# A change to a kernel

A Trainium2 kernel in Tile. Each change is traced through the code before it is run; then its result is given, and at the end why.

## The inputs

From the reference program:

~~~python
D_MODEL = 1024
BATCH = 1
SEQ = 256
DEPTH = 2
GRID_W = 64
CTX_LEN = 256
RW_HEADS = 6
RW_HEAD_DIM = 64
RW_WIDTH = 384
RW_DECAY_LORA = 64
RW_AAA_LORA = 64
RW_GATE_LORA = 128
RW_GN_EPS = 64e-5
S5_GROUPS = 16
S5_GROUP_CH = 16
S5_WIDTH = 256
S5_STATE = 64
S5_DT_MIN = 1e-3
S5_DT_MAX = 1e-1
ML_HEADS = 4
ML_HEAD_DIM = 96
ML_WIDTH = 384
ML_CHUNK = 64
ML_EPS = 1e-5
D_FF = 2816
N_BRANCH = 3
N_MOD = 9
LN_EPS = 1e-5
DEEPNORM_ALPHA = (2.0 * DEPTH) ** 0.25
DEEPNORM_BETA = (8.0 * DEPTH) ** -0.25
CONV_COLS = 3 * RW_WIDTH + 2 * ML_WIDTH
IN_SPLITS = (CONV_COLS, ML_WIDTH, ML_WIDTH, 4 * ML_HEADS, S5_WIDTH, RW_DECAY_LORA, RW_AAA_LORA, RW_GATE_LORA, N_BRANCH * D_MODEL)
IN_WIDTH = CONV_COLS + 2 * ML_WIDTH + 4 * ML_HEADS + S5_WIDTH + RW_DECAY_LORA + RW_AAA_LORA + RW_GATE_LORA + N_BRANCH * D_MODEL
kernel_name = 'hybrid_rwkv7_s5_mlstm_prefix_dit'
~~~

The reference program's inputs, by name, type and shape:

~~~text
x: float32 [1, 256, 1024]
c: float32 [1, 1024]
ctx: float32 [1, 256, 1024]
c_ctx: float32 [1024]
ada_w: float32 [2, 1024, 9216]
ada_b: float32 [2, 9216]
ln_g: float32 [2, 3, 1024]
ln_b: float32 [2, 3, 1024]
ffn_w_gate: float32 [2, 2, 1024, 2816]
ffn_w_up: float32 [2, 2, 1024, 2816]
ffn_w_down: float32 [2, 2, 2816, 1024]
w_in: float32 [2, 1024, 6288]
conv_w: float32 [2, 3, 3, 1920]
rw_w0: float32 [2, 2, 384]
rw_w_up: float32 [2, 2, 64, 384]
rw_a0: float32 [2, 2, 384]
rw_a_up: float32 [2, 2, 64, 384]
rw_g_up: float32 [2, 128, 384]
rw_k_k: float32 [2, 384]
rw_k_a: float32 [2, 384]
rw_r_k: float32 [2, 6, 64]
rw_gn_g: float32 [2, 384]
rw_gn_b: float32 [2, 384]
s5_a_re: float32 [2, 2, 16, 64]
s5_a_im: float32 [2, 2, 16, 64]
s5_log_dt: float32 [2, 2, 16]
s5_b_re: float32 [2, 2, 16, 64, 16]
s5_b_im: float32 [2, 2, 16, 64, 16]
s5_c_re: float32 [2, 2, 16, 16, 64]
s5_c_im: float32 [2, 2, 16, 16, 64]
s5_d: float32 [2, 256]
s5_glu_w: float32 [2, 256, 256]
s5_glu_b: float32 [2, 256]
ml_gate_b: float32 [2, 2, 2, 4]
ml_norm_g: float32 [2, 384]
up_rw: float32 [2, 384, 1024]
up_s5: float32 [2, 256, 1024]
up_ml: float32 [2, 384, 1024]
br_gate_b: float32 [2, 3072]
w_out: float32 [2, 1024, 1024]
~~~

## The kernel

This version passes the check below. Parts that the changes do not touch are left out, as marked.

~~~python
import numpy as np
import concourse.bass as bass
import concourse.tile as tile
from concourse import mybir
F32 = mybir.dt.float32
F32R = mybir.dt.float32r
AF = mybir.ActivationFunctionType
OP = mybir.AluOpType
AX = mybir.AxisListType.X
PSUM = bass.MemoryType.PSUM
DRAM = bass.MemoryType.DRAM
ALPHA = 4.0 ** 0.25
# ... lines 13 to 47 left out
def layout(i):
    i = {k: np.asarray(v) for k, v in i.items()}
# ... lines 50 to 117 left out
FILL = (
# ... lines 119 to 123 left out
class Net:
    def __init__(self, tc, I, out, dump=None):
        self.tc, self.nc, self.I, self.out = tc, tc.nc, I, out
# ... lines 127 to 139 left out
    def split(self, x, hi, lo, eng=None):
        nc = self.nc
        nc.scalar.activation(hi, x, AF.Copy)
# ... lines 143 to 174 left out
    def small(self, name="mx"):
        return self.pp.tile([128, 512], F32, name=name, tag="mx", bufs=self.pbufs[1])
    def prep(self, name):
        return self.pp.tile([128, 512], F32, name=name, tag="mp", bufs=self.pbufs[2])
    def rsqrt(self, x):
        self.nc.gpsimd.tensor_tensor(x, x, self.mhalf[:, :x.free_size()], op=OP.pow)
    def spread(self, out, col):
        c = col.to_broadcast([128, 128]) if col.free_size() == 1 else col
# ... lines 183 to 192 left out
    def load_silu_c(self, pool):
        nc = self.nc
        self.sc = pool.tile([128, 2, 1024], F32, name="sc", tag="sc", bufs=1)
        nc.scalar.dma_start(self.sc.rearrange("p v k -> p (v k)"), self.I["cv"].rearrange("v k -> (v k)").unsqueeze(0).to_broadcast([128, 2048]))
        nc.scalar.activation(self.sc, self.sc, AF.Silu)
    def ada_first(self, pool, c):
# ... lines 199 to 207 left out
        ps = self.small("ada")
# ... lines 209 to 216 left out
        def rest():
            r = pool.tile([128, 512], F32, name="adar", tag="adar", bufs=1)
            nc.vector.tensor_copy(r, ps)
            pt = self.small("adat")
# ... lines 221 to 238 left out
    def pivot(self):
        nc = self.nc
        pm = self.small("piv")
# ... lines 242 to 244 left out
    def norm_add(self, pool, py, m, v, gate):
        w = slice(256 * v, 256 * v + 256)
        self.nc.vector.scalar_tensor_tensor(self.t[:, m, w], py, gate, self.t[:, m, w], op0=OP.mult, op1=OP.add)
    def norm_sum(self, pool, m, v):
        nc = self.nc
        w = slice(256 * v, 256 * v + 256)
# ... lines 251 to 265 left out
    def norm_stats(self, pool, v):
# ... lines 267 to 269 left out
        pb = self.small("lnb")
# ... lines 271 to 284 left out
    def norm_end(self, pool, l, j, v, nxt, stats):
        nc = self.nc
        V, A = nc.vector, nc.scalar
        w = slice(256 * v, 256 * v + 256)
# ... lines 289 to 291 left out
        if nxt is None:
            for k in range(8):
                x = self.t[:, k, w]
                V.tensor_tensor(x, x, mean, op=OP.subtract)
                V.tensor_tensor(x, x, rstd, op=OP.mult)
                A.activation(x, x, AF.Identity, scale=lng[:, k:k + 1], bias=lnb[:, k:k + 1])
# ... lines 298 to 300 left out
        gs, bs = (pool.tile([128, 8], F32, name=n, tag=n, bufs=2) for n in ("gs", "bs"))
        ga = self.gap.tile([128, 16], F32, name="ga", tag="ga", bufs=2)
        nc.gpsimd.tensor_scalar(gs[:, 0:8], self.m(ln_, v, sc), 1.0, 1.0, op0=OP.add, op1=OP.mult)
        nc.gpsimd.tensor_tensor(bs[:, 0:8], gs[:, 0:8], lnb, op=OP.mult)
        nc.gpsimd.tensor_tensor(bs[:, 0:8], bs[:, 0:8], self.m(ln_, v, sh), op=OP.add)
        nc.gpsimd.tensor_tensor(gs[:, 0:8], gs[:, 0:8], lng, op=OP.mult)
        nc.gpsimd.tensor_scalar(ga[:, 0:8], lng, ALPHA, 0.0, op0=OP.mult, op1=OP.add)
        nc.gpsimd.tensor_scalar(ga[:, 8:16], lnb, self.nlb[:, 3 * l + j:3 * l + j + 1], ALPHA, op0=OP.add, op1=OP.mult)
        for k in range(8):
            x = self.t[:, k, w]
            V.tensor_tensor(x, x, mean, op=OP.subtract)
            V.tensor_tensor(x, x, rstd, op=OP.mult)
            u = pool.tile([128, 256], F32, name="lnu", tag="lnu", bufs=3)
            A.activation(u, x, AF.Identity, scale=gs[:, k:k + 1], bias=bs[:, k:k + 1])
# ... lines 315 to 330 left out
    def ffn(self, pool, l, j, vecs, gate, nxt, slots, ahead=None, rest=None):
        nc = self.nc
        tok = (256 * vecs[0], 512)
        both = len(vecs) == 2
# ... lines 335 to 337 left out
        def gate_up(f, W, r):
            a, b = r
            U = self.U(a, b)
            pg = self.dense("pg")
            self.mm3(pg[:, :b - a], W[0], U, K8)
            pu = self.dense("pu")
            self.mm3(pu[:, :b - a], W[1], U, K8)
            glu(f, r, pg, pu)
        def glu(f, r, pg, pu):
            a, b = r
            s = pool.tile([128, 512], F32, name="s", tag="tmp", bufs=3)
            nc.scalar.activation(s[:, a:b], pg[:, :b - a], AF.Silu)
            nc.vector.tensor_tensor(s[:, a:b], s[:, a:b], pu[:, :b - a], op=OP.mult)
# ... lines 351 to 354 left out
        def down(m, W, f0, f1, vs):
            a, b = 256 * vs[0], 256 * vs[-1] + 256
            py = self.dense("py")
            self.mm3(py[:, :b - a], W, lambda part, f: H[f][part][:, a:b], [(f - f0, f) for f in range(f0, f1)])
            for v in vs:
                self.norm_add(pool, py[:, 256 * v - a:256 * v - a + 256], m, v, hg[:, v, m:m + 1])
                if f1 == 22:
                    self.norm_sum(pool, m, v)
        for f0, f1 in ((0, 8), (8, 16), (16, 22)):
            f = f0
            if rest and f0 == 0:
                with self.pool("first") as ip:
                    then = self.ada_first(ip, 0)
                    W = [load(0)]
                    pp = [[self.dense(n) for n in ("pg", "pu")] for f in (0, 1)]
# ... lines 370 to 441 left out
    def s5_small(self, pool, l):
        nc, tt = self.nc, self.nc.vector.tensor_tensor
        ts = nc.vector.tensor_scalar
        T = lambda n: pool.tile([128, 16], F32, name=n, tag="s5" + n, bufs=1)
# ... lines 446 to 452 left out
        ts(lr, are, -1e-4, None, op0=OP.min)
        tt(th, aim, dt, op=OP.mult)
        tt(e, lr, dt, op=OP.mult)
# ... lines 456 to 458 left out
        tt(m4, rm, rm, op=OP.mult)
        tt(m4, m4, m4, op=OP.mult)
        ts(k, th, 1 / TWO_PI, MAGIC, op0=OP.mult, op1=OP.add)
        ts(k, k, -MAGIC, None, op0=OP.add)
# ... lines 463 to 488 left out
        ts(a, pw[:, 0, :, 1], -1.0, None, op0=OP.add)
        b = pw[:, 1, :, 1]
        tt(d, lr, lr, op=OP.mult)
        tt(e, aim, aim, op=OP.mult)
        tt(d, d, e, op=OP.add)
        nc.vector.reciprocal(d, d)
        tt(cr, a, lr, op=OP.mult)
        tt(e, b, aim, op=OP.mult)
        tt(cr, cr, e, op=OP.add)
        tt(cr, cr, d, op=OP.mult)
        tt(ci, b, lr, op=OP.mult)
        tt(e, a, aim, op=OP.mult)
        tt(ci, ci, e, op=OP.subtract)
        tt(ci, ci, d, op=OP.mult)
# ... lines 503 to 511 left out
        for q, (src, f) in enumerate(((0, 1.0), (0, -1.0), (1, -1.0))):
            ts(lc[:, q, 0], pw[:, src, 0:8, 1:5], f, None, op0=OP.mult)
            ts(lc[:, q, 1], pw[:, src, 8:16, 4:0:-1], f, None, op0=OP.mult)
        return ph[1], lb, lc, d8
    def s5_prep(self, pool, l, small, ada):
        ext = pool.tile([128, 2, 20, 32], F32, name="s5ext", tag="s5ext", bufs=1)
        self.nc.vector.memset(ext[:, :, 4:10], 0.0)
        ph, lb, lc, d8 = small
# ... lines 520 to 525 left out
        def double(t, n, m):
# ... lines 527 to 529 left out
            cn, sn = (t[:, r, :, n - 1:n].to_broadcast([128, 16, m]) for r in range(2))
# ... lines 531 to 554 left out
    def s5_pair(self, pool, l, i, ph, lb, lc, d8, ext):
        nc = self.nc
        st = {}
        T = lambda n, shape: pool.tile(shape, F32, name=n, tag=n, bufs=1)
        v2 = lambda x: x.rearrange("p (d i) k -> p d i k", d=2)[:, :, i]
        def angles():
# ... lines 561 to 566 left out
            lo = [v2(ph[0][:, r]).unsqueeze(2).to_broadcast(F) for r in range(2)]
            hi = [v2(ph[1][:, r]).unsqueeze(3).to_broadcast(F) for r in range(2)]
            for r, (x, y, op) in enumerate(((0, 1, OP.subtract), (1, 0, OP.add))):
                nc.scalar.activation(t[:, r, :, 0:16], v2(ph[0][:, r]), AF.Copy)
# ... lines 571 to 573 left out
        def tables():
            t = T("s5tab", [128, 4, 2, 128])
            z = lambda x: x.rearrange("p (s c) -> p s c", s=2)
            for q, (r, f) in enumerate(((0, 1.0), (1, -1.0), (1, 1.0), (1, -1.0))):
                nc.scalar.activation(t[:, q, 0], st["e"][:, r, 0], AF.Copy, scale=f)
                nc.scalar.activation(z(t[:, q, 1]), z(st["e"][:, r, 1])[:, :, ::-1], AF.Copy, scale=f)
# ... lines 580 to 585 left out
        w4 = lambda x: x.unsqueeze(3).to_broadcast(F)
        b4 = lambda x: x.unsqueeze(2).to_broadcast(F)
# ... lines 588 to 608 left out
        def turn():
            ps = self.small("s5s")
# ... lines 611 to 615 left out
            nc.scalar.activation(st["m"][:, 128:640], ps, AF.Copy)
        def within():
# ... lines 618 to 620 left out
            ps = self.small("s5k")
# ... lines 622 to 624 left out
            nc.scalar.activation(dg, ident[:, 96:128], AF.Copy, scale=d8[:, i:i + 1])
# ... lines 626 to 630 left out
            for s in range(4):
                for t in range(4):
                    q = 32 * (3 + s - t if t >= s else s - t)
                    nc.scalar.activation(st["m"][32 * s:32 * s + 32, 32 * t:32 * t + 32], ps[q:q + 32, 0:32] if t >= s else ps[q:q + 32, 32:64], AF.Copy)
            nc.scalar.dma_start(self.s5t[l][i][:, 0:1152], st["m"])
        return load, stack, lambda: (turn(), within()), angles, tables
    def exp_small(self, pool, out, x):
        ts, tt = self.nc.vector.tensor_scalar, self.nc.vector.tensor_tensor
# ... lines 639 to 641 left out
        ts(y, x, 88.0, -87.0, op0=OP.min, op1=OP.max)
        ts(n, y, 1.0 / LN2, MAGIC, op0=OP.mult, op1=OP.add)
        ts(n, n, -MAGIC, None, op0=OP.add)
        for c in (0.693359375, LN2 - 0.693359375):
            self.nc.vector.scalar_tensor_tensor(y, n, -c, y, op0=OP.mult, op1=OP.add)
        ts(p, y, 1.0 / 5040, 1.0 / 720, op0=OP.mult, op1=OP.add)
        for c in (1.0 / 120, 1.0 / 24, 1.0 / 6, 0.5, 1.0, 1.0):
            tt(p, p, y, op=OP.mult)
            ts(p, p, c, None, op0=OP.add)
        ts(n, n, 127.0, 8388608.0, op0=OP.add, op1=OP.mult)
        self.nc.vector.tensor_copy(i, n)
        tt(out, p, i.bitcast(F32), op=OP.mult)
    def sincos(self, e, sn, cs, x, t):
        A = self.nc.scalar
        e.tensor_scalar(x, x, PI_DN, -PI_DN, op0=OP.min, op1=OP.max)
        A.activation(sn, x, AF.Sin)
        A.activation(t, x, AF.Sin, scale=0.5)
# ... lines 659 to 678 left out
    def win(self, l, i, a=0, b=512, W=None, room=None):
        W = W or self.wtile(self.I["win"][l, i])
        ps = (room or self.dense)("pz")
        self.mm3(ps[:, :b - a], W, self.U(a, b), self.K8)
        return ps[:, :b - a]
    def win_halves(self, l, i, a, b=512):
        ps = self.dense("pz")
# ... lines 686 to 692 left out
    def mixer(self, l, pool):
        nc = self.nc
        A, G = nc.scalar, nc.gpsimd
# ... lines 696 to 720 left out
        def evac(i, ps):
            x = stage.tile([128, 512 - a0], F32, name="sg", tag="st", bufs=2)
            A.activation(x, ps, AF.Tanh, scale=0.5, bias=half[:, i:i + 1])
            A.dma_start(self.gates[i][:, a0:], x)
        rest = list(range(24))
        def products(ahead):
# ... lines 727 to 752 left out
            for g, i in enumerate(rest):
                ps = self.dense("pz")[:, :n]
# ... lines 755 to 761 left out
            for m in range(8):
                acc = self.um[:, m]
                for q in (1, 2):
                    sg = self.rp.tile([128, 256], F32, name="usg", tag="usg", bufs=2)
                    nc.sync.dma_start(sg, self.gates[8 * q + m][:, a0:])
                    pu = self.dense("pup")[:, :n]
                    yield from mm(pu, i, U, True, True)
                    i += 1
                    o = acc if q == 1 else sg
                    nc.vector.scalar_tensor_tensor(o, sg, 1.0, pu, op0=OP.add, op1=OP.mult)
                nc.vector.tensor_tensor(acc, acc, sg, op=OP.add)
        def take(i, ps, a, b):
            if i < 9:
                w = self.P("conv", 9, 9 * i)
                x = zp.tile([128, 512], F32, name="cz", tag="cz", bufs=3)
                A.activation(x[:, a:b], ps, AF.Copy)
                A.activation(z[i][:, a:b], ps, AF.Copy, scale=w[:, 4:5])
                self.conv(x, 128, w, z[i], range(a // 256, b // 256))
            elif i == 9:
                A.activation(wa[0][0:64, a:b], ps[0:64], AF.Tanh)
                A.activation(wa[1][64:128, a:b], ps[64:128], AF.Copy)
            elif i == 10:
                A.activation(gd[:, a:b], ps, AF.Tanh, scale=0.5)
                G.tensor_scalar(gd[:, a:b], gd[:, a:b], 1.0, 1.0, op0=OP.add, op1=OP.mult)
            elif i < 13:
                for q in range(4):
                    for t in range(4):
                        o = us[32 * t:32 * t + 32, 4 * (i - 11) + q, a // 4:b // 4]
                        (nc.vector.tensor_copy if t == 3 else lambda o, x: A.activation(o, x, AF.Copy))(o, ps[32 * q:32 * q + 32, t::4])
            else:
                x = stage.tile([128, 512], F32, name="st", tag="st", bufs=2)
                A.activation(x[:, a:b], ps, AF.Copy)
                A.dma_start(zml[i - 13 if i < 19 else 6][:, a:b], x[:, a:b])
        with self.pool(f"ml{l}") as mp:
            with self.pool(f"s5w{l}") as sw:
                us = sw.tile([128, 8, 128], F32, name="s5us")
                W = [self.nextw(self.I["win"][l, i]) for i in (11, 12)]
                for v in range(2):
                    for i, w in zip((11, 12), W):
                        a, b = 256 * v, 256 * v + 256
                        take(i, self.win(l, i, a, b, w, self.prep if v else None), a, b)
# ... lines 803 to 806 left out
            for y in range(2):
                tts = range(2, 4) if last and y else range(4)
                for t2 in (tts[:2], tts[2:]):
# ... lines 810 to 822 left out
                    for t in t2:
                        x = stage.tile([128, 512], F32, name="st", tag="st", bufs=2)
                        if y == 0:
                            A.activation(x[:, :384], pv[t][:, :384], AF.Copy)
                        else:
                            A.activation(x[:, :384], pv[t][:, :384], AF.Tanh, scale=0.5)
                        A.dma_start(zvo[:, y, t, :], x[:, :384])
            qk = [mp.tile([96, 512], F32, name=f"qk{i}") for i in range(8)]
            for i in range(8):
# ... lines 832 to 837 left out
                A.activation(o[:, a:], x[:, a:], AF.Copy, scale=w[:96, 4:5])
                self.conv(x, 96, w, o, st)
                th = mp.tile([128, 512], F32, name="th", tag="kw")[:96]
                A.activation(th[:, a:], o[:, a:], AF.Tanh, scale=0.5)
# ... lines 842 to 859 left out
        with self.pool(f"sb{l}", "right") as stage, self.pool(f"rw{l}") as rp:
            self.rp = rp
            if last:
                self.branches(rp, "am", 12, 256, 0)
            more = products(4)
            next(more)
            def filler(n):
                for _ in range(n):
                    next(more, None)
            self.rwkv(l, rp, z, wa, gd, outs, filler)
    def mlstm(self, l, pool, qk, zvo, pg, outs):
        nc = self.nc
        V, A, G, T = nc.vector, nc.scalar, nc.gpsimd, nc.tensor
        tt, ts = V.tensor_tensor, V.tensor_scalar
# ... lines 874 to 876 left out
        V.memset(vt[:, :, :, 96:97], 1.0)
# ... lines 878 to 882 left out
        for n in ("F", "a", "M", "bc", "iw"):
            rows[n] = pool.tile([R, 512], F32, name="g" + n)
            if n != "F":
                V.memset(rows[n], 0.0)
        F, a, M, bc, iw = rows.values()
        I, lf, m, em = a, F, bc, bc
        one = pool.tile([R, 256], F32, name="gone")
        V.memset(one, 1.0)
        V.memset(F, 0.0)
        bI = pool.tile([R, 1], F32, name="glbi")
        V.memset(bI, 0.0)
        for d in range(2):
            nc.sync.dma_start(F[32 * d:32 * d + 4, :], pg[32 * d:32 * d + 4, :])
            nc.sync.dma_start(I[32 * d:32 * d + 4, :], pg[64 + 32 * d:68 + 32 * d, :])
            nc.sync.dma_start(bI[32 * d:32 * d + 4], self.I["pm"][l][64 + 32 * d:68 + 32 * d, PM["glb"]:PM["glb"] + 1])
        A.activation(F, F, AF.Identity, bias=self.P("glb")[0:R])
        A.activation(I, I, AF.Identity, bias=bI)
        A.activation(M, F, AF.Abs)
        A.activation(M, M, AF.Exp, scale=-1.0)
        A.activation(M, M, AF.Ln, bias=self.cst[0:R, C_EPS + 2:C_EPS + 3])
        V.scalar_tensor_tensor(lf, F, 0.0, M, op0=OP.min, op1=OP.subtract)
        m0 = pool.tile([R, 4], F32, name="m0")
        V.memset(m0, 0.0)
        rd = [slice(0, 4), slice(32, 36)]
# ... lines 907 to 909 left out
        for s in range(2):
            for d in range(2):
                V.tensor_tensor_scan(seq(bc, d, s), one[rd[d]], seq(lf, d, s), 0.0, op0=OP.mult, op1=OP.add)
        tt(a, I, bc, op=OP.subtract)
        for s in range(2):
            for d in range(2):
                V.tensor_tensor_scan(seq(M, d, s), seq(a, d, s), seq(a, d, s), m0[rd[d], s:s + 1], op0=OP.max, op1=OP.max)
                if s == 0:
                    e = 0 if d else 255
                    tt(m0[rd[d], 1:2], M[rd[d], e:e + 1], bc[rd[d], e:e + 1], op=OP.add)
                    ts(m0[rd[d], 2:3], M[rd[d], e:e + 1], -1.0, None, op0=OP.mult)
        tt(m, bc, M, op=OP.add)
        A.activation(em, m, AF.Exp, scale=-1.0)
        for d in range(2):
            A.activation(iw[rd[d], 0:256], a[rd[d], 0:256], AF.Exp, bias=m0[rd[d], 2:3])
            A.activation(iw[rd[d], 256:512], M[rd[d], 256:512], AF.Exp, bias=m0[rd[d], 1:2], scale=-1.0)
        ts(M, M, -1.0, None, op0=OP.mult)
        pc = self.small("pcol")
# ... lines 928 to 932 left out
        A.activation(col.rearrange("p a b c -> p (a b c)"), pc[:, :12 * R], AF.Copy)
        c0 = pool.tile([96, 2, 4, 97], F32, name="c0")
        kw = pool.tile([128, 2, 2, 4, 96], F32, name="kw", tag="kw")
        for st in range(2):
            pk = self.prep("pk")
            for h in range(4):
                T.transpose(pk[:, 96 * h:96 * h + 96], qk[4 + h][:, 128 * st:128 * st + 128], ident[:96, :96])
            for d in range(2):
                tt(kw[:, d, st], pk[:, :384].rearrange("p (h c) -> p h c", h=4),
                   col[:, 2, st, 32 * d:32 * d + 4].unsqueeze(2).to_broadcast([128, 4, 96]), op=OP.mult)
        for d in range(2):
            pc0 = self.small("pc0")
# ... lines 945 to 947 left out
            A.activation(c0[:, d].rearrange("p h c -> p (h c)"), pc0[:96, :388], AF.Copy)
        for s in outs:
            hs = pool.tile([128, 2, 4, 96], F32, name="hs", tag="hs", bufs=1)
            S = slice(256 * s, 256 * s + 256)
            for h in range(4):
                sc = self.small("sc")
# ... lines 954 to 957 left out
                for d in range(2):
                    r = 32 * d + h
                    mb = self.prep("mb")
                    T.matmul(mb[:, :256], ident[0:R, r:r + 1].to_broadcast([R, 128]), M[:, S], start=True, stop=True)
                    x = pool.tile([128, 2, 256], F32, name="dm", tag="dm", bufs=2)
                    for st in range(2):
                        j0, j1 = ((0, 128 * st + 128) if d else (128 * st, 256))
                        ts(x[:, st, j0:j1], mb[:, j0:j1], col[:, 0, 2 * s + st, r:r + 1], 0.0, op0=OP.add, op1=OP.min)
                        A.activation(x[:, st, j0:j1], x[:, st, j0:j1], AF.Exp)
                        dg = x[:, st, 128 * st:128 * st + 128]
                        G.affine_select(dg, dg, pattern=[[-1 if d else 1, 128]], compare_op=OP.is_ge, fill=0.0, base=0,
# ... lines 969 to 971 left out
                po = self.small("po")
# ... lines 973 to 980 left out
                if s == 0:
                    A.activation(x, pr, AF.Copy)
                else:
                    pi = self.small("pi")
# ... lines 985 to 988 left out
                    tt(x, pir, col[:, 2, 2:4, h:h + 33:32].unsqueeze(3).to_broadcast([128, 2, 2, 97]), op=OP.mult)
                    tt(x, x, pr, op=OP.add)
                dn = pool.tile([128, 2, 2], F32, name="dn", tag="dn", bufs=2)
                ts(dn, x[:, :, :, 96], -1.0, None, op0=OP.mult)
                tt(dn, dn, x[:, :, :, 96], op=OP.max)
                V.scalar_tensor_tensor(dn, col[:, 1, 2 * s:2 * s + 2, h:h + 33:32], 2.0, dn, op0=OP.mult, op1=OP.max)
                V.reciprocal(dn, dn)
                tt(x[:, :, :, 0:96], x[:, :, :, 0:96], dn.unsqueeze(3).to_broadcast([128, 2, 2, 96]), op=OP.mult)
                tt(hs[:, :, h, :], x[:, :, 0, 0:96], x[:, :, 1, 0:96], op=OP.add)
            V.scalar_tensor_tensor(hs.rearrange("p t h c -> p (t h c)"), ot[:, 2 * s:2 * s + 2, :].rearrange("p t c -> p (t c)"), 1.0,
# ... lines 999 to 1002 left out
            V.tensor_reduce(mu, h3, axis=AX, op=OP.add)
            ts(mu, mu, 1.0 / 96, None, op0=OP.mult)
            B = lambda x: x.unsqueeze(2).to_broadcast([128, 8, 96])
# ... lines 1006 to 1008 left out
            V.tensor_reduce(mu, sq, axis=AX, op=OP.add)
            ts(mu, mu, 1.0 / 96, 4e-5, op0=OP.mult, op1=OP.add)
            self.rsqrt(mu)
            tt(h3, h3, B(mu), op=OP.mult)
            for ft in range(3):
                py = self.prep("pyt")
                for t in range(2):
                    T.transpose(py[:, 128 * t:128 * t + 128], hs[:, t].rearrange("p h c -> p (h c)")[:, 128 * ft:128 * ft + 128], ident)
                y = pool.tile([128, 256], F32, name="yml", tag="yml", bufs=2)
                A.activation(y, py[:, :256], AF.Copy, scale=self.P("mlg", 1, ft))
                nc.gpsimd.dma_start(self.Y[2 + ft][:, S], y)
    def s5(self, l, pool, us, outs):
        nc = self.nc
        V, A, G, T = nc.vector, nc.scalar, nc.gpsimd, nc.tensor
        tt, ts = V.tensor_tensor, V.tensor_scalar
# ... lines 1024 to 1030 left out
        for i in range(8):
# ... lines 1032 to 1039 left out
            pv = self.prep("s5v")
# ... lines 1041 to 1043 left out
            cos = tab[:, 0:1].to_broadcast([128, 2, 256])
# ... lines 1045 to 1049 left out
            mg = lambda d, n: rm[:, 8 * d + i:8 * d + i + 1].to_broadcast([128, n])
            for r in range(2):
                q = z[:, r, 128:192][:, ::-1]
                V.tensor_tensor_scan(q, mg(1, 64), q, 0.0, op0=OP.mult, op1=OP.add)
            for r in range(2):
                q = z[:, r, 0:128]
                V.tensor_tensor_scan(q, mg(0, 128), q, 0.0, op0=OP.mult, op1=OP.add)
            for r in range(2):
                q = z[:, r, 192:256][:, ::-1]
                V.tensor_tensor_scan(q, mg(1, 64), q, z[:, r, 128:129], op0=OP.mult, op1=OP.add)
# ... lines 1060 to 1063 left out
            py = self.small("s5y")
            T.matmul(py[:, c0:128], m[:, 0:128], us[:, i, c0:], start=True, stop=False)
# ... lines 1066 to 1068 left out
            for n, (d, a, b, o) in enumerate(moves):
                for r in range(2):
                    T.matmul(py[:, a:b], m[:, 128 + 256 * r + 128 * d:256 + 256 * r + 128 * d], x[:, r, 128 * d + a + o:128 * d + b + o],
                             start=False, stop=n == len(moves) - 1 and r == 1)
            for t in range(4):
                A.activation(y[32 * (i % 4):32 * (i % 4) + 32, i // 4, a0 + t::4], py[32 * t:32 * t + 32, c0:128], AF.Copy)
# ... lines 1075 to 1079 left out
        for mt in range(2):
            pq = self.small("pglu")
# ... lines 1082 to 1084 left out
            A.activation(sg[:, a0:], pq[:, a0:], AF.Tanh, scale=0.5, bias=glh[:, mt:mt + 1])
            ts(sg[:, a0:], sg[:, a0:], 0.5, 0.5, op0=OP.mult, op1=OP.add)
# ... lines 1087 to 1090 left out
    def head_rsqrt(self, sq, col, op, g, ind):
        ps = self.prep("phs")
# ... lines 1093 to 1098 left out
    def head_spread(self, out, col, f):
        for t in range(2):
            o = 6 * t + 2 * f
            for p in range(2):
                self.nc.tensor.matmul(out[64 * p:64 * p + 64, 128 * t:128 * t + 128], col[:, o + p:o + p + 1].to_broadcast([128, 64]),
                                      self.cst[:, C_ID:C_ID + 128], start=True, stop=True)
    def rwkv(self, l, pool, z, wa, gd, outs, filler):
        nc = self.nc
        V, A, G, T = nc.vector, nc.scalar, nc.gpsimd, nc.tensor
        tt, ts = V.tensor_tensor, V.tensor_scalar
# ... lines 1109 to 1120 left out
        mask = cst[:, C_MASK:C_MASK + 128].unsqueeze(1).to_broadcast([128, 4, 128])
        HP = [slice(0, 64), slice(64, 128)]
        QP = [[slice(64 * p + 32 * b, 64 * p + 32 * b + 32) for b in range(2)] for p in range(2)]
        Z = pool.tile([128, 6, 64], F32, name="zz", tag="zz", bufs=3)
        V.memset(Z, 0.0)
        E = [pool.tile([128, 4, 6, 64], F32, name=f"e{p}") for p in range(2)]
        gs = pool.tile([128, 384], F32, name="gsb")
        zt = pool.tile([128, 6, 64], F32, name="ztm")
        yk = pool.tile([128, 3, 256], F32, name="yk") if 0 in outs else None
        def keys(sp, s):
# ... lines 1131 to 1139 left out
            def scale():
                for f in range(3):
                    pn = self.prep("pn")
                    self.head_spread(pn, col, f)
                    tt(kn[:, f], kn[:, f], pn[:, :256], op=OP.mult)
            return kn, [squares, norms, scale]
        def gated(sp, s, name):
            gq = sp.tile([128, 3, 256], F32, name=name)
            gup = self.P("gup", 384)
            for f in range(3):
                pgg = self.small("pgg")
                T.matmul(pgg[:, :256], gup[:, 128 * f:128 * f + 128], gd[:, 256 * s:256 * s + 256], start=True, stop=True)
                A.activation(gq[:, f], pgg[:, :256], AF.Copy, scale=0.5)
            return gq
        def normed(sp, s, y, gq, bon):
            sq = sp.tile([128, 3, 256], F32, name="ysq", tag="ysq", bufs=1)
            col = sp.tile([128, 12], F32, name="ycol", tag="ycol", bufs=len(outs))
            def means():
                for f in range(3):
                    A.activation(gq[:, f], gq[:, f], AF.Copy, scale=self.P("gng", 1, f))
                self.dump(f"rw_y{l}{s}", y)
                for f in range(3):
                    pm = self.small("pym")
# ... lines 1163 to 1167 left out
            def scale():
                for f in range(3):
                    pm = self.prep("pyr")
# ... lines 1171 to 1175 left out
            return [means, norms, scale]
        first = None
        for s in range(2):
            full = s in outs
            fill = FILL[l][s]
            S = slice(256 * s, 256 * s + 256)
            w = 128 if full else 64
            KR, BT, AM, bon = {}, {}, {}, []
            WC = pool.tile([128, 4, 6], F32, name="WC", tag="WC", bufs=2)
            yf = pool.tile([128, 24, 64], F32, name="yf", tag="yf", bufs=1)
            G.memset(yf, 0.0)
            if s == 0:
                with self.pool(f"rwk{l}") as sp:
                    kn, todo = keys(sp, 0)
                    for f in todo:
                        f()
                        filler(fill["kn"])
            with self.pool(f"rwp{l}{s}") as sp:
# ... lines 1194 to 1202 left out
                def front(i):
                    d, f = divmod(i, 3)
                    pw = self.prep("pw")
# ... lines 1206 to 1209 left out
                    A.activation(sg, fl(pw[:, :256], d), AF.Tanh, scale=0.5, bias=self.half[:, 24 + i:25 + i])
                    A.activation(av, fl(pa, d), AF.Tanh, scale=0.5, bias=self.half[:, 30 + i:31 + i])
                    tanhs[i] = sg, av
                def mid(i):
                    d, f = divmod(i, 3)
                    sg, av = tanhs[i]
                    ts(sg, sg, 0.5, 0.5, op0=OP.mult, op1=OP.add)
                    cs, ex, e2 = X("cs", 2), X("ex"), X("e2")
                    V.tensor_tensor_scan(cs, seg, sg, 0.0, op0=OP.mult, op1=OP.add)
                    tt(ex, cs, sg, op=OP.subtract)
                    A.activation(e2, cs, AF.Exp, scale=CDEC, bias=cst[:, C_EPS + 3:C_EPS + 4])
                    A.activation(ex, ex, AF.Exp, scale=-CDEC)
                    A.activation(cs, cs, AF.Exp, scale=-CDEC)
                    if full and d == 0:
# ... lines 1224 to 1229 left out
                    V.scalar_tensor_tensor(av, av, 1.0, fl(kn[:, f], d), op0=OP.add, op1=OP.mult)
                    kr = pool.tile([128, 4, 2, 64], F32, name="kr", tag="kr", bufs=6)
                    KR[d, f] = kr
# ... lines 1233 to 1235 left out
                    tt(bk[HP[1], :, 0], c4(kd[HP[1]]), c4(e2[HP[1]]), op=OP.mult)
                    tt(bk[:, :, 2], c4(kd), c4(e2), op=OP.mult)
                    if full:
                        G.tensor_tensor(kr[:, :, 1], c4(fl(R[f][:, S], d)), c4(cs), op=OP.mult)
                    A.activation(WC[:, :, i], cs[:, 63:256:64], AF.Copy)
                    if full and d:
                        G.tensor_tensor(bon[f], bon[f], fl(kd, d), op=OP.add)
                        G.tensor_tensor(bon[f], bon[f], R[f][:, S], op=OP.mult)
                def back(i):
                    d, f = divmod(i, 3)
                    bk, kr = bks[i % 2], KR[d, f]
                    bt = pool.tile([128, 2, 4, 64], F32, name="btm", tag="btm", bufs=6)
                    BT[d, f] = bt
                    pA = [self.prep("pA") for p in range(2)]
                    by = [bk[:, :, 1 - p:3 - p].rearrange("p c a t -> p c (a t)") for p in range(2)]
                    k3 = kr.rearrange("p c a t -> p c (a t)")
                    for c in range(4):
                        for p in range(2):
                            T.matmul(pA[p][:, 128 * c:128 * c + w], by[p][HP[p], c], k3[HP[p], c, :w], start=True, stop=True)
                    for p in range(2):
                        am = pool.tile([128, 4, 128], F32, name="am", tag="am", bufs=12)
                        AM[d, f, p] = am
                        tt(am[:, :, :w], pA[p].rearrange("p (c t) -> p c t", c=4)[:, :, :w], mask[:, :, :w], op=OP.mult)
                        u = 12 * d + 4 * f
                        for b in range(2):
                            q = QP[p][b]
                            A.activation(nt[q, :, u:u + 4].rearrange("p t c -> p c t"), am[q, :, 32 * b:32 * b + 32], AF.Copy, scale=-1.0)
                    pt = self.prep("pt")
# ... lines 1264 to 1266 left out
                    A.activation(bt[:, 0], p4[:, 0], AF.Copy)
                    for p in range(2):
                        A.activation(bt[HP[p], 1], p4[HP[1 - p], 1], AF.Copy)
                def values(i):
                    d, f = divmod(i, 3)
                    v = VV[f][:, S]
                    if d:
                        v = pool.tile([128, 256], F32, name="vrev", tag="vrev", bufs=1)
                        A.activation(v, VV[f][:, S][:, ::-1], AF.Copy)
                    pv = self.small("pvt")
                    for c in range(4):
                        for p in range(2):
                            T.matmul(pv[HP[1 - p], 64 * c:64 * c + 64], v[HP[p], 64 * c:64 * c + 64], ident[HP[p], HP[p]],
                                     start=True, stop=True)
                    for p in range(2):
                        A.activation(E[p][HP[1 - p], :, i, :], pv[HP[1 - p], :256].rearrange("p (c t) -> p c t", c=4), AF.Copy)
                front(0)
                mid(0)
                front(1)
                for i in range(6):
                    if i < 5:
                        mid(i + 1)
                    if i < 4:
                        front(i + 2)
                    filler(fill["unit"])
                    back(i)
                    values(i)
                xp.__exit__(None, None, None)
            with self.pool(f"rws{l}{s}", "right") as sp:
                Q = lambda n, t=None: sp.tile([128, 32, 32], F32, name=n, tag=t or n)
                F = lambda x: x.rearrange("p a b -> p (a b)")
                lt, xs, xd = Q("lt"), Q("xs"), Q("xd")
                V.transpose(F(lt), F(nt))
                V.memset(xs, 0.0)
                V.memset(F(xs)[:, 0:1024:33], 1.0)
                parts = ((V, "sola", 0, SOLVE[0]), (V, "solb", SOLVE[0], SOLVE[1]), (G, "solc", SOLVE[1], 31))
                for t in range(31):
                    n = 31 - t
                    filler(fill["step"] if t < fill["steps"] else 0)
                    work = []
                    for e, k, c0, c1 in parts:
                        most = max((31 - i) * (min(c1, i + 1) - c0) for i in range(31))
                        c1 = min(c1, t + 1)
                        if c1 > c0:
                            m = c1 - c0
                            x = sp.tile([128, most], F32, name=k, tag=k, bufs=1)[:, :n * m]
                            work.append((e, c0, c1, m, x.rearrange("p (n m) -> p n m", n=n)))
                    for e, c0, c1, m, x in work:
                        e.tensor_tensor(x, lt[:, t + 1:32, t:t + 1].to_broadcast([128, n, m]), xs[:, t:t + 1, c0:c1].to_broadcast([128, n, m]), op=OP.mult)
                    for e, c0, c1, m, x in work:
                        e.tensor_tensor(xs[:, t + 1:32, c0:c1], xs[:, t + 1:32, c0:c1], x, op=OP.add)
                yd = Q("yd", "lt")
                V.transpose(F(yd), F(xs))
                V.transpose(xd, xs.rearrange("p t j -> p j t"))
                for p in range(2):
                    for b in range(2):
                        A.activation(yf[QP[p][b], :, 32 * b:32 * b + 32], yd[QP[p][b], :, 0:24].rearrange("p t u -> p u t"), AF.Copy)
                zs = sp.tile([128, 24, 32], F32, name="zs", tag="zs")
                filler(fill["inv"])
                for g in range(2):
                    pz = self.small("pzz")
                    for n in range(12):
                        u = 12 * g + n
                        for p in range(2):
                            T.matmul(pz[QP[p][1], 32 * n:32 * n + 32], AM[g, n // 4, p][QP[p][0], n % 4, 32:64], xd[QP[p][0], :, u],
                                     start=True, stop=True)
                    for p in range(2):
                        A.activation(zs[QP[p][1], 12 * g:12 * g + 12, :].rearrange("p u t -> p (u t)"), pz[QP[p][1], :384], AF.Copy)
                filler(fill["inv"])
                for g in range(2):
                    pz = self.small("pzy")
                    for n in range(12):
                        u = 12 * g + n
                        for p in range(2):
                            T.matmul(pz[QP[p][0], 32 * n:32 * n + 32], zs[QP[p][1], u, :], yd[QP[p][1], :, u], start=True, stop=True)
                    for p in range(2):
                        A.activation(yf[QP[p][0], 12 * g:12 * g + 12, 32:64], pz[QP[p][0], :384].rearrange("p (u t) -> p u t", t=32),
                                     AF.Copy, scale=-1.0)
            with self.pool(f"rwc{l}{s}", "right") as sp:
                todo = []
                if s == 0:
                    kn, todo = keys(sp, 1)
                elif first:
                    todo = normed(sp, 0, yk, gated(sp, 0, "gqk"), first)
                if full:
                    ys = sp.tile([128, 2, 3, 256], F32, name="ysm")
                    y = sp.tile([128, 3, 256], F32, name="yn") if s else yk
                    gq = gated(sp, s, "gq")
                    for f in range(3):
                        pb = self.small("pbon")
# ... lines 1357 to 1426 stand in the diff
                    continue
                for f in normed(sp, 1, y, gq, bon):
                    f()
                    filler(fill["yn"])
                filler(1000)
                if s == 1 and 0 in outs:
                    self.new_u()
                    self.branches(pool, "am", 12, 0, 0)
                for v, y in ((1, y),) if l else ((0, yk), (1, y)):
                    w = slice(0, 256) if l else slice(256 * v, 256 * v + 256)
                    for f in range(3):
                        self.split(y[:, f], self.uh[:, f, w], self.ul[:, f, w])
                    self.dump(f"yk{l}{v}", y)
    def branches(self, pool, tag, bufs, a, o):
        for k in range(3, 8):
            x = pool.tile([128, 512 - a], F32, name="ystg", tag=tag, bufs=bufs)
            self.nc.sync.dma_start(x, self.Y[k - 3][:, a:])
            w = slice(o, o + 512 - a)
            self.split(x, self.uh[:, k, w], self.ul[:, k, w])
    def merge(self, l, pool, vecs, nxt, ahead):
        nc = self.nc
        a, b = 256 * vecs[0], 512
        n = b - a
        for k in (0, 4):
            nc.sync.dma_start(self.t[:, k:k + 4, a:b], self.res[k:k + 4, :, a:b].rearrange("k p t -> p k t"))
        for k in range(8):
            self.residual(self.t[:, k, a:b], self.ga, k)
        U = self.U(*((0, 256) if len(vecs) == 1 else (0, 512)))
        ym = []
        for m in range(8):
            one = len(vecs) == 1
            wu = self.weights(self.I["up"][l, m][:, :3 if one else 8, :].rearrange("p k c -> p (k c)"), (3 if one else 8, 128))
            acc = pool.tile([128, 512], F32, name="macc", tag="macc", bufs=2)
            for q, (k0, k1) in enumerate(UP[:1] if one else UP):
                sg = pool.tile([128, 512], F32, name="msg", tag="msg", bufs=3)
                nc.sync.dma_start(sg[:, a:b], self.gates[8 * q + m][:, a:b])
                pu = self.dense("pup")
                self.mm3(pu[:, :n], wu, U, [(k, k) for k in range(k0, k1)])
                o = acc if q == 0 else sg
                nc.vector.scalar_tensor_tensor(o[:, a:b], sg[:, a:b], 1.0, pu[:, :n], op0=OP.add, op1=OP.mult)
                if q:
                    nc.vector.tensor_tensor(acc[:, a:b], acc[:, a:b], sg[:, a:b], op=OP.add)
            if one:
                nc.vector.tensor_tensor(acc[:, a:b], acc[:, a:b], self.um[:, m], op=OP.add)
            h = pool.tile([128, 512], F32R, name=f"mh{m}")
            o = pool.tile([128, 512], F32R, name=f"mo{m}")
            self.split(acc[:, a:b], h[:, a:b], o[:, a:b])
            ym.append((h, o))
        hg = pool.tile([128, 2, 8], F32, name="hg", tag="hg", bufs=1)
        for v in vecs:
            nc.vector.tensor_scalar(hg[:, v], self.m(l, v, 5), 0.5, None, op0=OP.mult)
        def out(m, W, vs):
            a, b = 256 * vs[0], 256 * vs[-1] + 256
            po = self.dense("pout")
            self.mm3(po[:, :b - a], W, lambda part, k: ym[k][part][:, a:b], self.K8)
            for v in vs:
                self.norm_add(pool, po[:, 256 * v - a:256 * v - a + 256], m, v, hg[:, v, m:m + 1])
                self.norm_sum(pool, m, v)
        wo = lambda m: self.wtile(self.I["wo"][l, m])
        if len(vecs) == 1:
            for m in range(8):
                out(m, wo(m), vecs)
            self.new_u()
            self.norm_end(pool, l, 1, 1, nxt, self.norm_stats(pool, 1))
            return
        for m in range(4):
            out(m, wo(m), vecs)
        self.last(pool, l, 1, vecs, nxt, ahead, wo, lambda m, w, v: out(m, w, (v,)))
    def run(self):
        tc, nc = self.tc, self.nc
        self.ada_done = {(0, o) for o in range(16)}
        with self.pool("wb", "right") as self.wb, self.pool("const") as cp, self.pool("u") as self.up_, tc.tile_pool(name="dram", bufs=1, space=DRAM) as self.dp:
            self.cst = cp.tile([128, NC], F32, name="cst")
            self.pa = cp.tile([128, NPA], F32, name="pa")
            self.mod = [cp.tile([128, 2, 72], F32, name=f"mod{l}") for l in range(2)]
            self.s5m = [cp.tile([128, 16], F32, name=f"s5m{l}") for l in range(2)]
            self.s5t = [self.dp.tile([8, 128, 2176], F32, name=f"s5t{l}") for l in range(2)]
            self.mhalf = cp.tile([128, 16], F32, name="mhalf")
            nc.gpsimd.memset(self.mhalf, -0.5)
            self.nlb = cp.tile([128, 6], F32, name="nlb")
            self.sums, self.prev, self.gap, self.ahead = {}, {}, cp, []
            up = lambda l, j: [self.I[n][l, j, 0] for n in ("wg", "wu")]
            for l in range(2):
# ... lines 1510 to 1512 left out
                with self.pool(f"fs{l}") as sp, self.pool(f"fa{l}") as fp:
                    small = []
                    gp = self.pool(f"fg{l}")
                    def rest():
# ... lines 1517 to 1523 left out
                        self.s5_prep(p, l, small, ada)
                    def early():
                        small.extend(self.s5_small(sp, l))
# ... lines 1527 to 1560 left out
    def first(self, pool, k):
# ... lines 1562 to 1566 left out
        for v in range(2):
            w = slice(256 * v, 256 * v + 256)
# ... lines 1569 to 1573 left out
    def bias_means(self, pool):
# ... lines 1575 to 1579 left out
        pl = self.small("lb")
        nc.tensor.matmul(pl[:, 0:6], self.cst[:, C_ONE:C_ONE + 128], ls, start=True, stop=True)
        nc.vector.tensor_copy(self.nlb, pl[:, 0:6])
def kernel(**inputs):
    import concourse.bacc as _bacc
    from concourse.bass_utils import run_bass_kernel_spmd as _run
    arrays = {f"in_{k}_dram": v for k, v in layout(inputs).items()}
    nc = _bacc.Bacc("TRN2", target_bir_lowering=False, num_devices=1)
    I = {k[3:-5]: nc.dram_tensor(k, v.shape, mybir.dt.from_np(v.dtype), kind="ExternalInput").ap() for k, v in arrays.items()}
# ... lines 1589 to 1594 left out
~~~

## The check

Each version is built for the chip and then run in the instruction-level simulator with its race detector on. The run must end, and the outputs must be finite and agree with the reference within bounds. A version can fail by a data race, a semaphore race, a deadlock, NaN or inf, wrong values, a read of memory that it has not written, or a refusal by the build. The simulator fills memory that was never written with NaN and refuses most reads of bytes that still belong to an earlier tile. Tile gives a tile its slot at its first write; tiles of one tag take their slots in the order in which the code first writes them, while other ready work may be reordered; a deadlock over slots is found when the kernel is built.

## Change 1, to the kernel above

~~~diff
--- before.py
+++ after.py
@@ -1357,70 +1357,66 @@
                         T.matmul(pb[:, :256], brk[:, f], bon[f], start=True, stop=True)
                         tt(bon[f], VV[f][:, S], pb[:, :256], op=OP.mult)
                         V.scalar_tensor_tensor(bon[f], bon[f], self.P("gnb", 1, f), gq[:, f], op0=OP.add, op1=OP.mult)
-                for (d, f, p), am in AM.items():
-                    V.tensor_copy(am[HP[p], :, 0:64], KR[d, f][HP[p], :, 0, :])
                 D2 = lambda x: x.rearrange("p i t -> p (i t)")
-                def out_(c, Z):
-                    py = self.small("pY")
-                    for i in range(6):
-                        for p in range(2):
-                            o = py[HP[p], 64 * i:64 * i + 64]
-                            T.matmul(o, Z[HP[p], i, :], KR[i // 3, i % 3][HP[p], c, 1, :], start=True, stop=False)
-                            T.matmul(o, E[p][:, c, i, :], AM[i // 3, i % 3, p][:, c, 64:128], start=False, stop=True)
+                PAIRS = [(i, p) for i in range(6) for p in range(2)]
+                G64 = lambda x, i: x[:, 64 * (i % 3):64 * (i % 3) + 64]
+                def values_part(c):
+                    pg = [self.small("pG"), self.prep("pG")]
+                    for i, p in PAIRS:
+                        T.matmul(G64(pg[i // 3], i)[HP[p]], AM[i // 3, i % 3, p][HP[1 - p], c, 0:64], E[p][HP[1 - p], c, i, :],
+                                 start=i % 3 == 0, stop=False)
+                    return pg
+                def state_part(c, Z):
+                    py = self.prep("pY")
+                    for i, p in PAIRS:
+                        T.matmul(py[HP[p], 64 * i:64 * i + 64], Z[HP[p], i, :], KR[i // 3, i % 3][HP[p], c, 1, :], start=i == 0, stop=False)
+                    return py
+                def rows_part(c, py):
+                    for i, p in PAIRS:
+                        T.matmul(py[HP[p], 64 * i:64 * i + 64], E[p][:, c, i, :], AM[i // 3, i % 3, p][:, c, 64:128], start=False, stop=True)
                     p4 = py[:, :384].rearrange("p (d f t) -> p d f t", d=2, f=3)
                     A.activation(ys[:, 0, :, 64 * c:64 * c + 64], p4[:, 0], AF.Copy)
                     A.activation(ys[:, 1, :, 192 - 64 * c:256 - 64 * c][:, :, ::-1], p4[:, 1], AF.Copy)
-                late = None
+                I3 = [slice(0, 3), slice(3, 6)]
+                pg = None
                 for c in range(4):
-                    pg, pu, pz = ((lambda x: [x[:, 0:256], x[:, 256:512]])(self.small(n)) for n in ("pG", "pU", "pZ"))
-                    Zn = Z
-                    if c:
-                        Zn = pool.tile([128, 6, 64], F32, name="zz", tag="zz", bufs=3)
-                    I3 = [slice(0, 3), slice(3, 6)]
-                    for g in range(2):
-                        for p in range(2):
-                            if c:
-                                tt(E[p][HP[p], c, I3[g]], zt[HP[p], I3[g]], wc[HP[p], I3[g]], op=OP.mult)
-                            else:
-                                V.tensor_copy(E[p][HP[p], c, I3[g]], Z[HP[p], I3[g]])
-                        for f in range(3):
-                            for p in range(2):
-                                T.matmul(pg[g][HP[p], 64 * f:64 * f + 64], AM[g, f, p][:, c, 0:64], E[p][:, c, 3 * g + f, :], start=True, stop=True)
-                        if c:
-                            tt(Zn[:, I3[g]], zt[:, I3[g]], wc[:, I3[g]], op=OP.mult)
-                    Z = Zn
-                    filler(fill["g"])
-                    for g in range(2):
-                        A.activation(gs[:, 192 * g:192 * g + 192], pg[g][:, :192], AF.Copy)
-                        for f in range(3):
-                            i = 3 * g + f
-                            for p in range(2):
-                                T.matmul(pu[g][HP[p], 64 * f:64 * f + 64], yf[HP[p], 12 * g + 4 * f + c, :], gs[HP[p], 64 * i:64 * i + 64],
-                                         start=True, stop=True)
-                    filler(fill["u"])
-                    for g in range(2):
-                        A.activation(D2(E[0][HP[0], c, I3[g]]), pu[g][HP[0], :192], AF.Copy, scale=-1.0)
-                        ts(D2(E[1][HP[1], c, I3[g]]), pu[g][HP[1], :192], -1.0, None, op0=OP.mult)
-                        for f in range(3):
-                            for p in range(2):
-                                T.matmul(pz[g][HP[p], 64 * f:64 * f + 64], BT[g, f][:, p, c, :], E[p][:, c, 3 * g + f, :], start=True, stop=True)
-                    wc = WC[:, c, :].unsqueeze(2).to_broadcast([128, 6, 64])
-                    for g in range(2):
-                        tt(D2(zt[:, I3[g]]), pz[g][:, :192], D2(Z[:, I3[g]]), op=OP.add)
-                    if full:
-                        if late:
-                            out_(*late)
-                        late = (c, Z)
-                    filler(fill["z"])
+                    more = s == 0 or c < 3
+                    with self.tc.manual_schedule(engines={mybir.EngineType.PE}):
+                        pG = pg or values_part(c)
+                        for i, p in PAIRS:
+                            T.matmul(G64(pG[i // 3], i)[HP[p]], KR[i // 3, i % 3][HP[p], c, 0, :], Z[HP[p], i, :], start=False, stop=True)
+                        filler(fill["g"])
+                        A.activation(gs[:, :192], pG[0][:, :192], AF.Copy)
+                        V.tensor_copy(gs[:, 192:], pG[1][:, :192])
+                        pu = [self.small("pU"), self.prep("pU")]
+                        for i, p in PAIRS:
+                            T.matmul(pu[p][HP[p], 64 * i:64 * i + 64], yf[HP[p], 4 * i + c, :], gs[HP[p], 64 * i:64 * i + 64], start=True, stop=True)
+                        if full:
+                            py = state_part(c, Z)
+                        if c < 3:
+                            pg = values_part(c + 1)
+                        filler(fill["u"])
+                        A.activation(D2(E[0][HP[0], c]), pu[0][HP[0], :384], AF.Copy, scale=-1.0)
+                        ts(D2(E[1][HP[1], c]), pu[1][HP[1], :384], -1.0, None, op0=OP.mult)
+                        if more:
+                            pz = self.small("pZ")
+                            for i, p in PAIRS:
+                                T.matmul(pz[HP[p], 64 * i:64 * i + 64], BT[i // 3, i % 3][:, p, c, :], E[p][:, c, i, :], start=True, stop=True)
+                        if full:
+                            rows_part(c, py)
+                        if more:
+                            Zn = pool.tile([128, 6, 64], F32, name="zz", tag="zz", bufs=3)
+                            for g in range(2):
+                                tt(D2(zt[:, I3[g]]), pz[:, 192 * g:192 * g + 192], D2(Z[:, I3[g]]), op=OP.add)
+                                tt(Zn[:, I3[g]], zt[:, I3[g]], WC[:, c, I3[g]].unsqueeze(2).to_broadcast([128, 3, 64]), op=OP.mult)
+                            Z = Zn
+                        filler(fill["z"])
                     if c and todo:
                         todo.pop(0)()
                 if s == 0:
-                    Z = pool.tile([128, 6, 64], F32, name="zz", tag="zz", bufs=3)
-                    tt(Z, zt, wc, op=OP.mult)
                     self.dump(f"rw_z{l}", Z)
                 if not full:
                     continue
-                out_(*late)
                 tt(y, ys[:, 0], ys[:, 1], op=OP.add)
                 if s == 0:
                     first = bon
~~~

### Trace

1. The diff in order.
 - The loop copying `KR[d, f][HP[p], :, 0, :]` into `am[HP[p], :, 0:64]` goes.
 - `out_` becomes `state_part` and `rows_part`, with pY moved from tag mx to mp.
 - `values_part` is new: two PSUM tiles, pG[0] in mx and pG[1] in mp, filled with K=64 products.
 - Each trip of the chunk loop, `todo` apart, sits in its own `manual_schedule(engines={PE})`. The copies of Z into E go, pU becomes two tiles by p, pZ one tile of 384 columns.
 - Zn is made at the end of each trip, and the final Z product and `out_(*late)` go.

2. Removed copy: who needs the KR rows inside AM? The old product was `AM[g, f, p][:, c, 0:64]` with `E[p][:, c, i]` over 128 rows. Rows HP[p] held KR against Z, and rows HP[1-p] held the masked product against the values. The new code takes `AM[...][HP[1-p], c, 0:64]` with `E[p][HP[1-p], c, i, :]`, then `KR[...][HP[p], c, 0, :]` with `Z[HP[p], i, :]`. The sum has the same terms. `rows_part` reads only AM columns 64:128, which the copy never touched. No remaining printed line needs it.

3. Written-bits of pG. `start=i % 3 == 0` is true for i=0 and i=3, for both p. For i=0, p=0 the output is partitions 0–63, so the clear covers quadrants 0 and 1 of that bank. For p=1 it covers quadrants 2 and 3. The Trainium skill's PSUM page says a first matmul clears bits over the whole bank on the quadrants it writes, and that a later matmul without the flag overwrites where the bit is clear.
 - i=1 writes columns 64:128 with bits clear: overwrite. i=2 likewise on 128:192. i=3 starts again in the other tile.
 - The KR matmuls then find the bits set and add, as intended.
 - No start comes after a partial sum in the same bank and quadrants.

4. pY by the same test. `start=i == 0` clears quadrants 0–1 at p=0 and 2–3 at p=1, before any other column there. i=1..5 overwrite columns 64 to 383. `rows_part` adds with start False. Both parts address `py[HP[p], 64*i:64*i+64]`, so the columns agree, 6*64 = 384 of 512.

5. Row tiles: can two PE writes from different row tiles meet in one bank and quadrant? For p=0, `values_part` uses rows 64–127 into partitions 0–63, and the KR product uses rows 0–63 into the same partitions. The PSUM page reports a collision when such writes coincide, and Tile gives only queue order.
 - At c=0 they are nearest: the last write of pG[0] is i=2; six products into pG[1] follow; then KR i=0 writes pG[0]. For pG[1], (5,0) is followed by (5,1) and six KR products before KR i=3.
 - From c=1 on, pZ and, when `full`, `rows_part` stand between.
 - Matmuls start and complete in program order according to the same page, and the PE-only manual schedule appears meant to keep the written order. Distance makes simultaneous writes unlikely but is not a wait. This stays a residual risk.
 - Adjacent p=0 and p=1 products write different quadrants, which that page measures as clean between engines; for two row tiles it reports error in one bank × quadrant.

6. pU and the E writes. `yf[HP[p], 4 * i + c, :]` equals the old 12*g+4*f+c: i=5, c=3 gives 23 both ways. gs columns 0:192 come from pG[0] and 192:384 from pG[1], and matmul i reads 64*i, so i=3 starts at 192. ScalarE writes `E[0][HP[0], c]` and VectorE `E[1][HP[1], c]`, each [64, 6, 64] flattened to 384, from the partitions that pu[0] and pu[1] were written on. Each instruction has one PSUM input and an SBUF output, and both engines may read PSUM.

7. Is E's HP[p] half read before it is written, now that Z is no longer copied in? `values_part(c+1)` reads only HP[1-p], filled by `values(i)` for every c. The pZ product reads `E[p][:, c, i, :]` in full, after the two writes of step 6; `rows_part` is later still. Both halves have a writer.

8. pZ and Z. Each pZ matmul has start True and is alone on its columns; clearing bits does not change data, so finished columns survive. It fills 0:384 on all partitions, and the adds read 0:192 and 192:384.
 - Old: Z for c+1 was zt(c)*WC(c). New: Zn is made at the end of trip c from `WC[:, c, I3[g]]` over [128, 3, 64]. Same recurrence.
 - Last trip: for s=0, c=3 `more` holds, so the Z for s=1 is produced, as the removed final product did. For s=1, c=3 it is skipped and nothing later reads Z.
 - `state_part(c, Z)` runs before Z is rebound, so it uses the state entering the chunk, as the old `late = (c, Z)` did.

9. Output timing. `rows_part(3, py)` runs inside trip 3, before `tt(y, ys[:, 0], ys[:, 1])`. Destination 192-64c to 256-64c reversed is unchanged, and all four chunks of ys are written.

10. Slots, with PE in written order. `pbufs` is set in lines left out. First writes in mp run pG[1](c), pU[1](c), pY(c), pG[1](c+1).
 - With two slots: pG[1](0) in A, pU[1](0) in B. pY(0) takes A once gs is copied, which the pU matmuls already needed. pG[1](1) takes B after the `ts` on pU[1], which needs no later PE work. pU[1](1) needs A, released by the ys copies of `rows_part(0)`, already earlier in PE order.
 - mx runs pG[0](c), pU[0](c), pG[0](c+1), pZ(c), and two slots serve likewise: pZ(0) takes the slot pU[0](0) leaves.
 - `back` holds two pA at once in mp, and mlstm's `po` and `pi` are live together in mx, so two looks to be the floor.
 - After trips 1 and 2 `todo` runs with one pG tile held in each tag. The printed `scale` parts use one tile at a time. No cycle follows.

11. zz has three slots: trip c keeps Z and Zn, and the older one is released once its readers finish. zt and gs are single tiles whose reuse Tile orders by its access history. Operand starts are 0 or 64, equal for stationary and moving in each product, so the row tiles are legal.

12. Weighing: the algebra, indices, bits and slots all close. The riskiest new access is the KR matmul adding into pG from the other row tile; program-order completion and six products between are what stand there. The unseen definition of `manual_schedule` is a smaller doubt. The forecast is a pass, with a bank conflict as the chief alternative.

Verdict before the run: it passes the check (chance of passing: 71 in 100).

### Result

The version failed with a data race.

~~~text
PsumBankConflict: PSUM bank conflict (core 0): PE WRITE(pG_7869) and the earlier PE WRITE(pG_7869) both use PSUM bank 5, partitions 0-31, and nothing orders them: the earlier instruction is PE instruction #3336 and engine PE is only synchronized with PE instructions through #3329. PSUM collision: two Tensor Engine matmuls from different row tiles (stationary operands at SBUF partitions 64 and 0, tiling mode 64x64) write the same PSUM bank quadrant (partitions 0-63 and 0-63) without ordering. The PE array runs different row tiles of one tiling mode concurrently; on trn2 this is NRT error 1004 (PSUM_COLLISION) at 4 or more fp32 columns per matmul and silently wrong sums at 1-2 columns.
Prior Instruction I-7875 :  PE Matmult out=[dt.float32@pG_7869_set+128:[[512, 64], [1, 64]]] in=[dt.float32@e0_6728_set+98432:[[1536, 64], [1, 64]], dt.float32@am_7013_set+32768:[[512, 64], [1, 64]]] start_tensor_calc=False stop_tensor_calc=False tile_size=(64, 64) tile_position=(64, 0) 
Current Instruction I-7883 :  PE Matmult out=[dt.float32@pG_7869_set:[[512, 64], [1, 64]]] in=[dt.float32@zz_6726_set:[[384, 64], [1, 64]], dt.float32@kr_6820_set:[[512, 64], [1, 64]]] start_tensor_calc=False stop_tensor_calc=True tile_size=(64, 64) tile_position=(0, 0) 
~~~

## Trying a fix

Step 5 found it: I-7875 is `values_part` at i=2, p=0 (SBUF partition 64, tile +128), I-7883 the `KR` product at i=0 (partition 0), both writing pG_7869, bank 5. Separate PSUM tiles, summed through `gs`, remove the meeting and keep the early values products.

~~~diff
--- before.py
+++ after.py
@@ -1365,5 +1365,5 @@
                     for i, p in PAIRS:
                         T.matmul(G64(pg[i // 3], i)[HP[p]], AM[i // 3, i % 3, p][HP[1 - p], c, 0:64], E[p][HP[1 - p], c, i, :],
-                                 start=i % 3 == 0, stop=False)
+                                 start=True, stop=True)
                     return pg
                 def state_part(c, Z):
@@ -1384,9 +1384,12 @@
                     with self.tc.manual_schedule(engines={mybir.EngineType.PE}):
                         pG = pg or values_part(c)
-                        for i, p in PAIRS:
-                            T.matmul(G64(pG[i // 3], i)[HP[p]], KR[i // 3, i % 3][HP[p], c, 0, :], Z[HP[p], i, :], start=False, stop=True)
-                        filler(fill["g"])
                         A.activation(gs[:, :192], pG[0][:, :192], AF.Copy)
                         V.tensor_copy(gs[:, 192:], pG[1][:, :192])
+                        pk = [self.small("pK"), self.prep("pK")]
+                        for i, p in PAIRS:
+                            T.matmul(G64(pk[i // 3], i)[HP[p]], KR[i // 3, i % 3][HP[p], c, 0, :], Z[HP[p], i, :], start=True, stop=True)
+                        filler(fill["g"])
+                        for g in range(2):
+                            tt(gs[:, 192 * g:192 * g + 192], pk[g][:, :192], gs[:, 192 * g:192 * g + 192], op=OP.add)
                         pu = [self.small("pU"), self.prep("pU")]
                         for i, p in PAIRS:
~~~

Each quadrant of a pG or pK tile now sees one row tile, and every slot reuse waits for an evacuation. With two slots per tag, pG, pK, pU and pY or pZ still rotate without a cycle, and `gs` needs no new SBUF. `state_part` and `rows_part` still share pY, but with 64 and 128 rows, as `out_` did. The risks are a slot cycle with `todo` or left-out code, or a hidden second conflict. Chance of passing: 77 in 100.

The patched version stopped with an error in the simulator.

~~~text
RuntimeError: I-7967: start=False matmul into pY_7920 outside an open accumulation group in that PSUM bank (none started, already stopped, or the data belongs to another group): missing start=True?
~~~

### A second try, on top of the first

The first fault is gone: the run got past the pG products, and a second fault hidden behind that race now shows. I-7967 names pY_7920. `state_part` opens pY with start only at i=0, once per half p, and writes twelve products; I-7967 lies 47 numbers after the tile, so it is likely one of the later `rows_part` products. There every product has `stop=True`, so the one at i=0 closes the group that all six column blocks of its half share, and the next product with `start=False` finds none open. In the old `out_` each start had its own stop. A repair can close each half once, after its last addition, at i=5. More starts in `state_part` would not help, since the first stop still ends the shared group. The same slip in pG went with the first patch.

~~~diff
--- before.py
+++ after.py
@@ -1374,5 +1374,5 @@
                 def rows_part(c, py):
                     for i, p in PAIRS:
-                        T.matmul(py[HP[p], 64 * i:64 * i + 64], E[p][:, c, i, :], AM[i // 3, i % 3, p][:, c, 64:128], start=False, stop=True)
+                        T.matmul(py[HP[p], 64 * i:64 * i + 64], E[p][:, c, i, :], AM[i // 3, i % 3, p][:, c, 64:128], start=False, stop=i == 5)
                     p4 = py[:, :384].rearrange("p (d f t) -> p d f t", d=2, f=3)
                     A.activation(ys[:, 0, :, 64 * c:64 * c + 64], p4[:, 0], AF.Copy)
~~~

Each half of pY now has one start at i=0 and one stop at i=5, and both evacuations follow the stops. Bits and sums are unchanged. The main risk is a group kept for the whole bank instead of per quadrant: the stop of (5, 0) would then leave (5, 1) outside. The zero region on trn2 goes by quadrant, which speaks against that. Slots around `todo` and wrong values at the end remain untested. Chance of passing: 77 in 100.

The patched version passed the check.

The run confirms the separate pG and pK tiles and the single stop per half of pY. The separate tiles remove the row-tile conflict; nothing was run on a chip. The stop at i=5 only quiets the simulator's group check: the PSUM page gives `last_mm` no observable effect, so a chip would compute the same with either stop. The slot argument of the first try takes two slots per tag, but `pbufs` is set in lines left out, and the place of I-7967 in `rows_part` is inferred, since the work of `filler` is not printed in full. Given up is the addition inside PSUM, for two more tiles and two VectorE adds per trip, though only the first trip lacked a wait. Neither copy's placement was tested alone.

## Why change 1 failed

The rule comes from the first message and the PSUM skill page: two matmuls from different row tiles of one tiling mode must not write one PSUM bank and quadrant without ordering. Before the change one 128-row product formed the whole sum, so no second row tile wrote that bank and quadrant. At the first chunk `Z` is ready long before, so the KR product brings no later wait.

The second rule comes from the simulator's message: where the simulator's group check applies, a `start=False` matmul needs an open group in its bank. Column blocks opened by one start share one group, so the stop belongs on the last addition of that half. The run passed with one stop for each half, so the stop of one half does not close the other's group.

On a chip the page gives error 1004 for such colliding writes of 4 or more columns; these have 64. It also says matmuls start and complete in program order, so harm at this spacing is unclear (not run).

The trace in hindsight. Step 5 reached the exact pair and let it go: "Distance makes simultaneous writes unlikely but is not a wait. This stays a residual risk." Having found no wait, it should have forecast a failure, since the check asks for ordering and the step itself says Tile gives such writes queue order only. Tracing what the KR product waits on at c=0 would have shown it: only `Z`, from a memset or an earlier loop, and `KR`, which the `pA` products of `back` had already read.

For later chunks step 5 gave only what stands between, which by itself orders nothing. There the KR product reads `Zn`, which VectorE makes from `pz`, whose matmuls PE issued after `values_part(c + 1)`. That wait orders the pair.

Step 12 speaks of "six products between"; between the two writes of the reported pair stand seven, since the product at i=2, p=1 comes before the six into the other tile. Step 2 noted the old 128-row product without drawing that it kept both halves in one row tile.

Steps 3 and 4 followed the starts and the written-bits, and those hold, but never asked where each group ends. The KR product and `rows_part` both stop at i=0 while other column blocks of the same group still have additions to come.

To carry over. When a 128-row matmul is split into 64-row ones from different row tiles that write one PSUM bank and quadrant, be it in different columns as the reported pair did, look on every trip, the first especially, for a wait through another engine or an explicit drain between the two row tiles; matmuls in between are not a wait. Where several column blocks share one start, check also that the stop comes only at the last addition of the group.
